# A change to a kernel

A Trainium2 kernel in raw Bass. Each change is traced through the code before it is run; then its result is given, and at the end why.

## The inputs

From the reference program:

~~~python
D_MODEL = 2048
BATCH = 1
SEQ = 256
DEPTH = 2
N_A_LAYERS = DEPTH // 2
N_B_LAYERS = DEPTH - N_A_LAYERS
SSM_GROUP = 16
SSM_GROUPS = D_MODEL // SSM_GROUP
SSM_STATE = 64
SCAN_CHUNK = 128
HEAD_DIM = 128
N_HEADS = D_MODEL // HEAD_DIM
DILATION_CFG = ((128, 1), (512, 4), (2048, 16))
N_GROUPS = len(DILATION_CFG)
ATTN_BLOCK = 128
D_FF = -(-8 * D_MODEL // (3 * 256)) * 256
EPS = 1e-6
RET_HEADS = 6
RET_W = RET_HEADS * HEAD_DIM
RET_CHUNK = 128
DIFF_HEADS = 4
DIFF_QK = HEAD_DIM // 2
DIFF_W = DIFF_HEADS * HEAD_DIM
Q_BLOCK = 128
LRU_W = 768
LRU_BLOCKS = 8
LRU_BW = LRU_W // LRU_BLOCKS
CONV_W = 4
LRU_C = 8.0
D_MIX = RET_W + DIFF_W + LRU_W
SPLIT_SIZES = (RET_W, RET_W, RET_W, RET_W,
               DIFF_W, DIFF_W, DIFF_W, DIFF_W,
               LRU_W, LRU_W)
D_IN = sum(SPLIT_SIZES)
ROPE_THETA = 10000.0
_drawn_inputs = setup_inputs
def setup_inputs(seed=0):
    out = dict(first_inputs(seed))
    for name, value in second_inputs(seed + 1).items():
        if name != "x":
            out[name + "_2"] = value
    return out
def setup_inputs(seed=0):
    import zlib
    import numpy as np
    out = dict(_drawn_inputs(seed))
    spreads = {}
    factors = {'mix_norm': 2.716,
     'ssm_a_re': 200.0,
     'kv_norm': 3.837,
     'k_norm': 8.0,
     'q_norm': 8.0,
     'diff_lambda_k1_2': 3.469,
     'diff_subln_g_2': 15.852,
     'lru_ba_2': 200.0,
     'lru_bx_2': 64.0,
     'lru_conv_b_2': 8.0,
     'lru_wa_2': 2.698,
     'post_norm_g_2': 3.33}
    for name, (base, spread) in spreads.items():
        noise = np.random.default_rng([zlib.crc32(name.encode()), seed]).standard_normal(out[name].shape)
        drawn = base * np.exp(spread * noise) if base else spread * noise
        out[name] = jnp.asarray(drawn.astype(out[name].dtype))
    for name, factor in factors.items():
        out[name] = (out[name] * factor).astype(out[name].dtype)
    return out
~~~

## The kernel

This version passes the check below. Parts that the changes do not touch are left out, as marked.

~~~python
import math
from contextlib import ExitStack
import numpy as np
import concourse.bass as bass
from concourse import mybir
F32 = mybir.dt.float32
F32R = mybir.dt.float32r
BF16 = mybir.dt.bfloat16
I32 = mybir.dt.int32
ALU = mybir.AluOpType
ACT = mybir.ActivationFunctionType
AX = mybir.AxisListType
P = 128
T = 256
TB = T // P
D = 2048
KT = D // P
# ... lines 18 to 24 left out
HEADS, DH = 16, 128
# ... lines 26 to 36 left out
TWO_PI_BELOW = 6.2831850
# ... lines 38 to 59 left out
def plan(w):
# ... lines 61 to 75 left out
    for name, ap, k, panels, cols in table:
        g = Gemm(name, ap, k // (P * CK), panels, cols, chunk0, panel0, uses)
        gemms[name] = g
        chunk0 += g.chunks * panels
# ... lines 80 to 97 stand in the diff
        self.eng, self.sem, self.n = eng, sem, 0
    def link(self, instruction):
        self.n += 1
        instruction.then_inc(self.sem, 1)
        self.eng.wait_ge(self.sem, self.n)
GAINS = ["mix0", "ffn0", "kv", "mix1", "ffn1", "pre0", "pre1", "skip"]
# ... lines 104 to 109 left out
def program(nc, w, c, out):
    G = plan(w)
    with ExitStack() as ctx:
        def sb(name, shape, dt=F32):
            return ctx.enter_context(nc.sbuf_tensor(name, shape, dt))
        def sem(name):
            return ctx.enter_context(nc.semaphore(name))
# ... lines 117 to 121 left out
        gains = sb("gains", [P, len(GAINS), KT])
# ... lines 123 to 128 left out
        ps = ctx.enter_context(nc.psum_tensor("ps", [P, 8, 512], F32))
        def at(kb, name, shape, dt=F32):
            with ExitStack() as scope:
                if kb:
                    scope.enter_context(nc.sbuf_tensor(f"before_{name}", [P, int(kb * KB // 4)], F32))
                return scope.enter_context(nc.sbuf_tensor(name, shape, dt))
        xh = at(0, "x_hi", [P, KT, T], F32R)
        xl = at(16, "x_lo", [P, KT, T], F32R)
# ... lines 137 to 148 left out
        x_tr = sem("x_tr")
# ... lines 150 to 156 left out
        head_link, s5_link = sem("head_link"), sem("s5_link")
# ... lines 158 to 160 left out
        q4 = at(0, "s5_q4", [P, 4, 4, T])
        r_re = at(16, "s5_r_re", [P, 4, T])
        r_im = at(20, "s5_r_im", [P, 4, T])
        cs = at(24, "s5_cs", [P, 2, 2, 4, T])
        p4 = at(40, "s5_p4", [P, 4, 4, T])
        uT = at(56, "s5_uT", [P, KT, T])
        bb_re = at(72, "s5_bb_re", [P, 64, 16])
        bb_im = at(76, "s5_bb_im", [P, 64, 16])
        c_re = at(80, "s5_c_re", [P, KT, 64])
        c_im = at(84, "s5_c_im", [P, KT, 64])
# ... lines 171 to 181 stand in the diff
        a_rows = at(121, "s5_a_rows", [P, P])
        dt_rows = at(121.5, "s5_dt_rows", [64, 2])
        dt_wide = at(122, "s5_dt_wide", [64, 2, 64])
        parity = at(122.5, "s5_parity", [P, 4])
# ... lines 186 to 188 left out
        s5_a_tr, s5_dt_wide, s5_dt_tr = sem("s5_a_tr"), sem("s5_dt_wide"), sem("s5_dt_tr")
        s5_log, s5_exp = sem("s5_log"), sem("s5_exp")
# ... lines 191 to 202 stand in the diff
        qT = at(40, "qT", [P, NG * HEADS, T])
        kT = at(88, "kT", [P, HEADS, T])
        vt = at(104, "v_tok", [P, TB, HEADS * DH])
# ... lines 206 to 211 left out
        slope = at(139.5, "slope", [P, HEADS, NG])
# ... lines 213 to 218 left out
        at_sum, at_qs, at_vs, at_sc, at_bias, at_max = sem("at_sum"), sem("at_qs"), sem("at_vs"), sem("at_sc"), sem("at_bias"), sem("at_max")
        at_exp, at_w, at_pt, at_wt = sem("at_exp"), sem("at_w"), sem("at_pt"), sem("at_wt")
        at_pv, at_oh, at_o = sem("at_pv"), sem("at_oh"), sem("at_o")
# ... lines 222 to 241 left out
        ds = at(127, "dif_s", [P, 2, 2, 384])
# ... lines 243 to 278 left out
        def _(sp):
            sp.dma_start(x[:], w["x"][0].rearrange("(b p) d -> p b d", p=P)).then_inc(x_in, 16)
            sp.dma_start(ident[:], c["ident"]).then_inc(ident_in, 16)
            rows = [w["mix_norm"][0], w["ffn_norm"][0], w["kv_norm"], w["mix_norm"][1], w["ffn_norm"][1],
                    w["pre_norm_g_2"][0], w["pre_norm_g_2"][1], w["ssm_d"][0]]
            for n, row in enumerate(rows):
                sp.dma_start(gain_rows[KT * n:KT * n + KT, :], row.rearrange("(k p) -> k p", p=P)).then_inc(par_in, 16)
            def load(g, q, col):
                for k in range(g.chunks):
                    sp.wait_ge(lo_done, g.chunk(q, k) + 1)
                    sp.dma_start(raw[:, k % RAW], g.w[k * CK * P:(k + 1) * CK * P, bass.ds(col, PANEL)]
                                 .rearrange("(t p) n -> p t n", p=P)).then_inc(raw_ready[k % RAW], 16)
            for g in G.values():
                with sp.Fori(g.first, g.panels // 2 + g.first) as i:
# ... lines 293 to 299 left out
                sp.dma_start(out[0, :, cols].rearrange("(b p) d -> p b d", p=P), x[:, :, cols]).then_inc(out_done, 16)
            sp.wait_ge(out_done, 16 * (D // PANEL))
# ... lines 302 to 308 stand in the diff
            pool.dma_start(a_rows[0:64, :], w["ssm_a_re"][0].rearrange("(j g) p -> j (g p)", g=2)).then_inc(s5_in, 16)
            pool.dma_start(a_rows[64:128, :], w["ssm_a_im"][0].rearrange("(j g) p -> j (g p)", g=2)).then_inc(s5_in, 16)
            pool.dma_start(dt_rows[:], w["ssm_log_dt"][0].rearrange("(j g) -> j g", g=2)).then_inc(s5_in, 16)
            pool.dma_start(tval[:], c["tval"]).then_inc(s5_in, 16)
            pool.dma_start(parity[:], c["parity"]).then_inc(s5_in, 16)
# ... lines 314 to 317 left out
            pool.dma_start(c_im[:], w["ssm_c_im"][0].rearrange("g h p -> (g h) p")
                           .rearrange("(k q) p -> q k p", q=P)).then_inc(s5_in, 16)
# ... lines 320 to 343 stand in the diff
            pool.dma_start(slope[:], c["slope"]).then_inc(at_in, 16)
            pool.dma_start(qkg[:, 0:NG], w["q_norm"][0].rearrange("g e -> e g"),
# ... lines 346 to 350 left out
            def at_queries(h, j):
                pool.wait_ge(at_sc, h + 1)
                pool.tensor_tensor(qst[:, j], qT[:].rearrange("p (g h) t -> p g h t", g=NG)[:, :, bass.ds(h, 1), :]
                                   .rearrange("p g a t -> p g (a t)"),
                                   gqk[:].unsqueeze(2).to_broadcast([P, NG, T]), ALU.mult).then_inc(at_qs, 1)
            def at_values(h, j):
                pool.wait_ge(at_pv, h + 1)
                pool.tensor_copy(vst[:, j], vt[:, :, bass.ds(h * DH, DH)]).then_inc(at_vs, 1)
            def at_sums(h, j):
                pool.wait_ge(at_exp, h + 1)
                pool.wait_ge(at_pt, h + 1)
# ... lines 362 to 364 left out
                for (dst, first), (_, second) in zip(group(0), group(1)):
                    last = pool.tensor_tensor(dst, first, second, ALU.add)
                last.then_inc(at_sum, 1)
                pool.wait_ge(at_sum, h * 2 + 1)
# ... lines 369 to 375 stand in the diff
            pool.dma_start(pos_i[:], w["positions_2"][0].rearrange("(b p) -> p b", p=P)).then_inc(b2_in, 16)
            for l in range(NLAYER2):
# ... lines 378 to 392 left out
        def _(act):
            al = Links(act, act_link)
            def split(g, q, ks):
                for k in ks:
                    act.wait_ge(raw_ready[k % RAW], g.raw_count(q, k))
                    act.wait_ge(chunk_used, g.chunk(q, k) + 1)
                    act.activation(whi[:, k % SPLIT], raw[:, k % RAW], ACT.Copy).then_inc(hi_done, 1)
            def whole_panel(g, q):
                act.wait_ge(chunk_used, g.done(q))
            def gate(g, q, j, func, scaled=True):
                whole_panel(g, q)
                act.wait_ge(evac_done, g.evacuated(q) - 1)
                for b in range(TB):
                    last = act.activation(gbuf[:, b], ps[:, 2 * j + b, :], func,
                                          scale=rstd[:, b:b + 1] if scaled else 1.0)
                last.then_inc(evac_done, 1)
            def store(g, q, j, dst, scaled=False):
                whole_panel(g, q)
                for b in range(TB):
                    last = act.activation(dst[:, b], ps[:, 2 * j + b, :], ACT.Copy,
                                          scale=rstd[:, b:b + 1] if scaled else 1.0)
                last.then_inc(evac_done, 1)
            def raw_heads(g, q, j, n):
                whole_panel(g, q)
                act.wait_ge(head_norm, n + 1)
                for b in range(TB):
                    last = act.activation(gbuf[:, b], ps[:, 2 * j + b, :], ACT.Copy, scale=rstd[:, b:b + 1])
# ... lines 420 to 423 left out
            def hidden_hi(xi, i):
                for u in range(2):
                    act.wait_ge(x_tr, xi * 2 + (u + 3))
                    act.activation(hh[:, bass.ds(i * 4 + 2 * u, 2), :],
                                   ps[:, 4 + u, :].rearrange("p (a t) -> p a t", a=2), ACT.Copy).then_inc(x_hi_done, 1)
            def heads_T(xi, dst, h0):
                for u in range(2):
                    act.wait_ge(x_tr, xi * 2 + (u + 3))
                    act.activation(dst[:, bass.ds(h0 + 2 * u, 2), :],
                                   ps[:, 4 + u, :].rearrange("p (a t) -> p a t", a=2), ACT.Copy).then_inc(x_done, 1)
# ... lines 434 to 442 left out
            def turn_hi(v, u):
                gain = TURNS[v]
                act.wait_ge(tr_ready, 8 * v + u + 1)
                for kk in range(2):
                    kt = 2 * u + kk
                    src = ps[:, 4 + u % 4, kk * T:(kk + 1) * T]
                    dst = uT[:, kt, :] if v == T_MIX0 else xh[:, kt, :]
                    scale = 1.0 if gain is None else gains[:, GAINS.index(gain), kt:kt + 1]
                    last = act.activation(dst, src, ACT.Copy, scale=scale)
# ... lines 452 to 469 left out
            def panels(g, evac, after=None, pending=None, late=None, v=None, mid=None, pending_mid=None):
# ... lines 471 to 484 left out
                if pairs > 2:
                    with act.Fori(1, pairs) as i:
# ... lines 487 to 491 left out
                last = 2 * pairs - 1
                if g.panels % 2:
# ... lines 494 to 501 stand in the diff
            act.activation(gains[:].rearrange("p a k -> p (a k)"), ps[:, 0, 0:P], ACT.Copy).then_inc(gain_ready, 1)
            sums_of_squares(N_MIX0)
            root(N_MIX0)
            for u in range(8):
                turn_hi(T_MIX0, u)
            act.wait_ge(s5_par, 1)
# ... lines 508 to 536 stand in the diff
                act.activation(xh[:, 4 * n:4 * n + 4, :], uT[:, 4 * n:4 * n + 4, :], ACT.Copy).then_inc(s5_gh, 1)
            panels(G["glu"], lambda q, j: gate(G["glu"], q, j, ACT.Sigmoid, False) if j == 0 else None)
            def ffn(layer, v, pending=None):
                g, x0 = G[f"gu{layer}"], (0, 27)[layer]
                def one(i, j):
# ... lines 542 to 551 left out
                with act.Fori(1, g.panels // 2) as i:
# ... lines 553 to 557 left out
            def head_panels(g, n0, dst, **more):
                mid = lambda q, j: head_sd(q + n0)
                evac, after = panels(g, lambda q, j: raw_heads(g, q, j, q + n0),
                                     lambda q, j: heads_T(q + (n0 + 11), dst, q * 4), mid=mid, **more)
                return evac, lambda: mid(g.panels - 1, 1), after
            last_heads, last_root, last_T = head_panels(G["k"], 0, kT, v=T_KV)
            last_v, _ = panels(G["v"], lambda q, j: store(G["v"], q, j, vt[:, :, bass.ds(q * PANEL, PANEL)], True),
# ... lines 565 to 569 left out
            def at_a(h, j):
# ... lines 571 to 576 left out
            def at_b(h, j):
                act.wait_ge(at_pt, h + 3)
                act.wait_ge(at_pv, h + 2)
                act.activation(wT[:], ps[:, 6, 0:384], ACT.Copy).then_inc(at_wt, 1)
            def at_c(h, j):
# ... lines 582 to 588 stand in the diff
                act.wait_ge(rope_ang, 1)
                act.activation(rope_cs[:, 1], rope_t[:, 0], ACT.Sin, scale=TWO_PI_BELOW)
                al.link(act.activation(rope_t[:, 1], rope_t[:, 0], ACT.Abs))
                act.activation(rope_cs[:, 0], rope_t[:, 1], ACT.Sin, bias=half_pi[:],
                               scale=-TWO_PI_BELOW).then_inc(rope_ready, 1)
            last_out = None
            for l in range(NLAYER2):
# ... lines 596 to 601 left out
                last_in, _ = panels(g, lambda q, j: store(g, q, j, proj[:, :, bass.ds(q * PANEL, PANEL)], True),
# ... lines 603 to 608 left out
                for u in range(10):
                    act.wait_ge(a_tr, 10 * l + u + 1)
                    dst = rT[:, 2 * u:2 * u + 2, :] if u < 6 else dT[:, 2 * u - 12:2 * u - 10, :]
                    act.activation(dst, ps[:, 4 + u % 4, :].rearrange("p (a t) -> p a t", a=2),
                                   ACT.Copy).then_inc(a_ev, 1)
                for h in range(RH):
                    act.wait_ge(r_o, RH * l + h + 1)
                    act.activation(tok[:, :, DH * h:DH * h + DH], ps[:, 2 + h % 2, 0:TB * DH]
                                   .rearrange("p (b e) -> p b e", b=TB), ACT.Copy).then_inc(r_ev, 1)
                def d_a(h):
                    act.wait_ge(d_max, DIFH * l + h + 1)
                    for m in range(2):
                        for b, (lo, hi) in enumerate(((0, 128), (128, 384))):
                            n = 2 * m + b
                            last = act.activation(ds[:, h % 2, m, lo:hi], ds[:, h % 2, m, lo:hi], ACT.Exp,
                                                  bias=dnegm[:, n:n + 1], accum_out=dden[:, n:n + 1])
                    last.then_inc(d_exp, 1)
                def d_b(h):
                    act.wait_ge(d_pt, DIFH * l + h + 1)
                    act.activation(dwT[:], ps[:, 0, 0:384], ACT.Copy).then_inc(d_wt, 1)
                    act.wait_ge(d_o, DIFH * l + h + 1)
                    act.activation(tok[:, :, RW + DH * h:RW + DH * h + DH], ps[:, 2 + h % 2, 0:TB * DH]
                                   .rearrange("p (b e) -> p b e", b=TB), ACT.Copy).then_inc(d_ev, 1)
# ... lines 632 to 637 left out
                act.activation(lru_p[:].rearrange("p a n -> p (a n)"), ps[0:LBW, 3, 0:64], ACT.Copy).then_inc(l_par, 1)
                act.wait_ge(l_e, l + 1)
                act.activation(lru_t[:, 1, :], lru_t[:, 0, :], ACT.Exp, scale=-1.0).then_inc(l_e2, 1)
                act.wait_ge(h_done, 5 * l + 1)
                for u in range(4):
                    act.wait_ge(l_xt, 4 * l + u + 1)
                    act.activation(lru_x[:, 2 * u:2 * u + 2, 3:T + 3], ps[0:LBW, 4 + u, :]
                                   .rearrange("p (a t) -> p a t", a=2), ACT.Copy).then_inc(l_x, 1)
# ... lines 646 to 652 left out
                act.activation(lru_y[:], lru_r[:], ACT.Tanh, scale=-1.0).then_inc(l_a, 1)
# ... lines 654 to 658 left out
                def out_panel(q, j, g=g, l=l):
                    cols = bass.ds(q * PANEL, PANEL)
                    store(g, q, j, tok[:, :, cols])
                    act.wait_ge(evac_done, g.evacuated(q))
                    for b in range(TB):
                        act.wait_ge(y_ssq, q * 2 + (8 * l + b))
                        act.activation(junk[:, 0:PANEL], tok[:, b, cols], ACT.Square,
                                       accum_out=y_sums[:, b, bass.ds(q, 1)]).then_inc(y_ssq, 1)
# ... lines 667 to 670 left out
                    act.activation(sdev[:], msq[:], ACT.Sqrt).then_inc(y_sd, 1)
            last_out()
# ... lines 673 to 681 stand in the diff
                for t in range(CK):
                    kt = CK * k + t
# ... lines 684 to 696 left out
            def panels(g, hi=xh, lo=xl, after=None, first=panel):
# ... lines 698 to 702 left out
                if pairs > 2:
                    with pe.Fori(1, pairs) as i:
# ... lines 705 to 711 left out
            def turn_hbuf(xi, ready, count):
                pe.wait_ge(ready, count)
                for u in range(2):
# ... lines 715 to 719 left out
                    last.then_inc(x_tr, 1)
# ... lines 721 to 752 left out
            pe.transpose(ps[:, 1, 0:P], a_rows[:], ident[:]).then_inc(s5_a_tr, 1)
            pe.wait_ge(s5_dt_wide, 1)
# ... lines 755 to 792 stand in the diff
                    chunk(g, 0, 0, k, hi, lo)
            panels(G["glu"], first=after_s5)
            def ffn(layer, v):
# ... lines 796 to 800 left out
                with pe.Fori(1, n) as i:
# ... lines 802 to 821 left out
            def at_scores(h, j):
                pe.wait_ge(at_qs, h + 1)
                pe.wait_ge(at_bias, h + 1)
                for g in range(NG):
                    pe.matmul(ps[:, 3 * j, g * P:g * P + P], qst[:, j, g, 0:P],
                              kT[:, bass.ds(h, 1), 0:P].rearrange("p a t -> p (a t)"), start=True, stop=True)
                for g in range(NG):
                    last = pe.matmul(ps[:, 3 * j + 1 + g // 2, (g % 2) * T:(g % 2) * T + T], qst[:, j, g, P:T],
                                     kT[:, bass.ds(h, 1), :].rearrange("p a t -> p (a t)"), start=True, stop=True)
                last.then_inc(at_sc, 1)
            def at_turn(h, j):
# ... lines 833 to 836 left out
                last.then_inc(at_pt, 1)
            def at_values(h, j):
                pe.wait_ge(at_wt, h + 2)
                pe.wait_ge(at_vs, h + 1)
                pe.wait_ge(at_o, h + 1)
# ... lines 842 to 848 stand in the diff
            for l in range(NLAYER2):
                panels(G[f"in{l}"], first=turned(T_PRE[l]))
# ... lines 851 to 882 left out
                def d_scores(h):
                    if h >= 2:
                        pe.wait_ge(d_m, DIFH * l + h - 1)
                    for m in range(2):
                        rows = slice(64 * m, 64 * m + 64)
                        s = ps[:, 4 + 2 * (h % 2) + m, :]
                        q, k = dT[rows, h, :], dT[rows, DIFH + h, :]
# ... lines 890 to 943 left out
        def _(dve):
            dl = Links(dve, dve_link)
            link = dl.link
            dve.nop().then_inc(lo_done, AHEAD)
            for start, n in ((evac_done, 2), (x_done, 2), (head_norm, 1), (s5_rot, 1), (s5_q, 2), (s5_z, 1),
                             (at_bias, 2), (at_o, 1)):
                dve.nop().then_inc(start, n)
            def split(g, q, ks):
                for k in ks:
                    dve.wait_ge(hi_done, g.chunk(q, k) + 1)
                    dve.wait_ge(chunk_used, g.chunk(q, k) + 1)
                    dve.tensor_tensor(wlo[:, k % SPLIT], raw[:, k % RAW], whi[:, k % SPLIT].bitcast(F32),
                                      ALU.subtract).then_inc(lo_done, 1)
# ... lines 957 to 963 left out
            def residual(g, q, j):
                dve.wait_ge(chunk_used, g.done(q))
                cols = x[:, :, bass.ds(q * PANEL, PANEL)]
                dve.tensor_tensor(cols, panel_ps(j), cols, ALU.add).then_inc(evac_done, 1)
            def hidden_lo(fi, i):
                for u in range(2):
                    dve.wait_ge(x_hi_done, fi * 2 + (u + 1))
                    tiles = bass.ds(i * 4 + 2 * u, 2)
                    dve.tensor_tensor(hl[:, tiles, :], ps[:, 4 + u, :].rearrange("p (a t) -> p a t", a=2),
                                      hh[:, tiles, :].bitcast(F32), ALU.subtract).then_inc(x_done, 1)
# ... lines 974 to 983 left out
            def turn_lo(v, u):
                gain = TURNS[v]
                dve.wait_ge(tr_hi, 8 * v + u + 1)
                for kk in range(2):
                    kt = 2 * u + kk
                    scale = 1.0 if gain is None else gains[:, GAINS.index(gain), kt:kt + 1]
                    last = dve.scalar_tensor_tensor(xl[:, kt, :], ps[:, 4 + u % 4, kk * T:(kk + 1) * T], scale,
                                                    xh[:, kt, :].bitcast(F32), ALU.mult, ALU.subtract)
# ... lines 992 to 1009 left out
            def panels(g, evac, pending=None, late=None, v=None, mid=None, pending_mid=None):
# ... lines 1011 to 1020 left out
                if pairs > 2:
                    with dve.Fori(1, pairs) as i:
# ... lines 1023 to 1032 left out
            def exp_to(dst, src, n, r, e, bits):
                link(dve.tensor_scalar(n, src, 1.0 / math.log(2.0), MAGIC, ALU.mult, ALU.add))
                link(dve.tensor_scalar(n, n, MAGIC, -127.0, ALU.subtract, ALU.max))
# ... lines 1036 to 1041 left out
                link(dve.scalar_tensor_tensor(dst, e, 1.0, bits.bitcast(F32), ALU.add, ALU.mult))
            def turns_of(phi, ang, n):
                link(dve.tensor_scalar(n, ang, 1.0 / (2 * math.pi), MAGIC, ALU.mult, ALU.add))
                link(dve.tensor_scalar(n, n, MAGIC, None, ALU.subtract))
                for part in (C1, C2, C3):
                    link(dve.scalar_tensor_tensor(ang, n, -part, ang, ALU.mult, ALU.add))
                link(dve.tensor_scalar(phi, ang, 1.0 / (2 * math.pi), 0.5, ALU.mult, ALU.min))
                return dve.tensor_scalar(phi, phi, -0.5, None, ALU.max)
            V = lambda n: par[:, n, :]
            dve.wait_ge(s5_in, 16 * 9)
            dve.tensor_copy(dt_wide[:], dt_rows[:].unsqueeze(2).to_broadcast([64, 2, 64])).then_inc(s5_dt_wide, 1)
# ... lines 1053 to 1065 left out
            turns_of(V(8), V(5), V(6)).then_inc(s5_par, 1)
# ... lines 1067 to 1074 left out
            for dst, (a, b), op in ((15, (0, 1), ALU.add), (16, (1, 0), ALU.subtract)):
                x_, y_ = (12, 13) if dst == 15 else (13, 12)
# ... lines 1077 to 1079 left out
                link(dve.tensor_tensor(V(dst), V(17), V(14), ALU.mult))
            wide = lambda n: V(n).unsqueeze(2).to_broadcast([P, 64, 16])
            tmp = whole[:].rearrange("p a t -> p (a t)").rearrange("p (j h) -> p j h", h=16)
            for dst, (m, n), op in ((bb_re, (b_re, b_im), ALU.subtract), (bb_im, (b_im, b_re), ALU.add)):
                link(dve.tensor_tensor(dst[:], m[:], wide(15), ALU.mult))
                link(dve.tensor_tensor(tmp, n[:], wide(16), ALU.mult))
                last = dve.tensor_tensor(dst[:], dst[:], tmp, op)
                if dst is bb_re:
                    link(last)
            last.then_inc(s5_par, 1)
            def s5_round(i, j):
# ... lines 1091 to 1136 stand in the diff
                                  xh[:, 4 * n:4 * n + 4, :].bitcast(F32), ALU.subtract).then_inc(s5_gl, 1)
            def glu(q, j):
# ... lines 1139 to 1143 left out
                cols = x[:, :, bass.ds((q - 1) * (PANEL // 2), PANEL)]
                dve.tensor_tensor(cols, cols, hbuf[:], ALU.add).then_inc(glu_added, 1)
            last_glu = panels(G["glu"], glu)
            def ffn(layer, v, pending):
                g, x0, n = G[f"gu{layer}"], (0, 27)[layer], G[f"gu{layer}"].panels // 2
                def last_product(i):
                    dve.wait_ge(x_tr, i * 2 + (2 * x0))
# ... lines 1151 to 1160 left out
                with dve.Fori(1, n) as i:
# ... lines 1162 to 1167 left out
            def head_squares(g, q, n, xi):
                dve.wait_ge(evac_done, g.evacuated(q))
                dve.wait_ge(x_tr, xi * 2 + 2)
# ... lines 1171 to 1175 left out
            def head_rms(n):
# ... lines 1177 to 1179 left out
                dve.tensor_tensor(by_head(hbuf), by_head(gbuf), hssq[:, 2].unsqueeze(3).to_broadcast([P, TB, 4, DH]),
# ... lines 1181 to 1190 left out
            def at_a(h, j):
                dve.wait_ge(at_sc, h + 3)
                for g in range(NG):
                    for lo, width, src in ((g * P, P, ps[:, 3 * j, g * P:g * P + P]),
                                           (3 * P + g * T, T, ps[:, 3 * j + 1 + g // 2, (g % 2) * T:(g % 2) * T + T])):
                        last = dve.scalar_tensor_tensor(score[:, j, lo:lo + width], dist[:, lo:lo + width],
                                                        slope[:, bass.ds(h, 1), g:g + 1].rearrange("p a b -> p (a b)"),
                                                        src, ALU.mult, ALU.add)
                last.then_inc(at_bias, 1)
            def at_top(h, j):
# ... lines 1201 to 1204 left out
            def at_b(h, j):
# ... lines 1206 to 1213 left out
            def at_c(h, j):
                dve.wait_ge(at_oh, h + 1)
# ... lines 1216 to 1222 stand in the diff
            def angles():
                dve.wait_ge(b2_in, 64)
# ... lines 1225 to 1228 left out
            def lam_of(l, lam_init):
# ... lines 1230 to 1233 left out
                link(dve.tensor_tensor(lam_col, lam_e[:, 0:1], lam_e[:, 1:2], ALU.subtract))
                link(dve.tensor_scalar(lam_col, lam_col, lam_init, None, ALU.add))
                link(dve.tensor_scalar(sub_g[:], sub_g[:], 1.0 - lam_init, None, ALU.mult))
            for l in range(NLAYER2):
# ... lines 1238 to 1244 left out
                for b in range(TB):
                    for col, n, half, first in ((C_RQ, 2 * RH, DH // 2, 0), (C_DQ, 4 * DIFH, DH // 4, 64)):
# ... lines 1247 to 1249 left out
                        cos, sin = (rope_cs[:, k, b, first:first + half].unsqueeze(1).to_broadcast([P, n, half])
                                    for k in range(2))
                        dve.tensor_tensor(t[0], x1, cos, ALU.mult)
                        dve.tensor_tensor(t[1], x2, sin, ALU.mult)
                        dve.tensor_tensor(t[2], x2, cos, ALU.mult)
                        link(dve.tensor_tensor(t[3], x1, sin, ALU.mult))
                        dve.tensor_tensor(x1, t[0], t[1], ALU.subtract)
# ... lines 1257 to 1266 left out
                def d_a(h):
                    dve.wait_ge(d_s, DIFH * l + h + 1)
                    for m in range(2):
                        last = dve.scalar_tensor_tensor(ds[:, h % 2, m, :], ps[:, 4 + 2 * (h % 2) + m, 0:384],
# ... lines 1271 to 1273 left out
                    for m in range(2):
                        for b, (lo, hi) in enumerate(((0, 128), (128, 384))):
                            last = dve.tensor_reduce(dnegm[:, 2 * m + b:2 * m + b + 1], ds[:, h % 2, m, lo:hi],
                                                     AX.X, ALU.max, negate=True)
                    last.then_inc(d_max, 1)
                def d_b(h):
# ... lines 1280 to 1282 left out
                    for b, (lo, hi) in enumerate(((0, 128), (128, 384))):
                        last = dve.tensor_scalar(ds[:, h % 2, 0, lo:hi], ds[:, h % 2, 0, lo:hi], drden[:, b:b + 1],
                                                 None, ALU.mult)
                    link(last)
                    for b, (lo, hi) in enumerate(((0, 128), (128, 384))):
                        last = dve.tensor_scalar(ds[:, h % 2, 1, lo:hi], ds[:, h % 2, 1, lo:hi], dlr[:, b:b + 1],
# ... lines 1289 to 1292 left out
                    dve.tensor_tensor(dw[:], ds[:, h % 2, 0, :], ds[:, h % 2, 1, :], ALU.subtract).then_inc(d_w, 1)
# ... lines 1294 to 1306 left out
                for b in range(TB):
                    last = dve.tensor_tensor(by_head(mixed)[:, b], by_head(mixed)[:, b],
                                             heads2[:, b].unsqueeze(2).to_broadcast([P, RH + DIFH, DH]), ALU.mult)
                last.then_inc(h_done, 1)
                dve.wait_ge(h_done, 5 * l + 1)
                for b in range(TB):
                    dif = tok[:, b, RW:RW + DW].rearrange("p (h e) -> p h e", e=DH)
                    last = dve.tensor_tensor(dif, dif, sub_g[:].unsqueeze(1).to_broadcast([P, DIFH, DH]), ALU.mult)
# ... lines 1315 to 1351 left out
                dve.tensor_tensor(lru_r[:], lru_r[:], tt(5).unsqueeze(2).to_broadcast([LBW, LB, T]), ALU.mult).then_inc(l_la, 1)
# ... lines 1353 to 1367 left out
                def out_panel(q, j, g=g):
                    dve.wait_ge(evac_done, g.evacuated(q))
                    cols = bass.ds(q * PANEL, PANEL)
                    dve.tensor_tensor(yg[:, :, cols], tok[:, :, cols],
                                      post_g[:, cols].unsqueeze(1).to_broadcast([P, TB, PANEL]), ALU.mult).then_inc(yg_done, 1)
# ... lines 1373 to 1388 left out
def tables():
    t = np.arange(T)
    c = {"ident": np.eye(P, dtype=np.float32)}
    c["tval"] = np.broadcast_to(t - P, (P, T)).astype(np.float32)
    rows = np.arange(P)[:, None]
    c["parity"] = np.concatenate([(rows // 16) % 2 == np.arange(2), rows // 64 == np.arange(2)], axis=1).astype(np.float32)
# ... lines 1395 to 1398 left out
    s = np.exp2(-8.0 * np.arange(1, NG * HEADS + 1) / (NG * HEADS)).reshape(HEADS, NG)
    c["slope"] = np.broadcast_to(-s, (P, HEADS, NG)).astype(np.float32)
# ... lines 1401 to 1426 left out
~~~

## The check

Each version is built for the chip and then run in the instruction-level simulator with its race detector on. The run must end, and the outputs must be finite and agree with the reference within bounds. A version can fail by a data race, a semaphore race, a deadlock, NaN or inf, wrong values, a read of memory that it has not written, or a refusal by the build. The simulator fills memory that was never written with NaN and refuses most reads of bytes that still belong to an earlier tile. The race detector takes semaphore waits and drains, with what follows from them, as order. Queue order serves between TensorE's matmuls and transposes, except in the row-tile case below; on another engine it does not order a compute instruction's write after an earlier compute instruction's read, whatever the distance. It also counts as data races, when nothing orders them, two engines on one PSUM bank and 32-partition quadrant, reads included; two matmuls from different row tiles of one tiling mode into one bank and quadrant; and two Pool instructions in which different Q7 cores both read or both write the same 16 partitions, the cores being counted from each operand's start partition. A wait on an engine's compute instruction covers its earlier compute instructions. Most reads of SBUF or PSUM bytes last written under another tensor's name are refused, padding included.

## Change 1, to the kernel above

~~~diff
--- before.py
+++ after.py
@@ -80,18 +80,18 @@
         panel0 += panels
         uses = [u + n * panels for u, n in zip(uses, g.per)]
     return gemms
-def heads_in_turn(eng, steps):
+def in_turn(eng, steps, count=HEADS):
     def edge(n):
         for offset, step in steps:
-            if 0 <= n + offset < HEADS:
+            if 0 <= n + offset < count:
                 step(n + offset, (n + offset) % 2)
     for n in range(-3, 2):
         edge(n)
-    with eng.Fori(1, HEADS // 2 - 2) as i:
+    with eng.Fori(1, count // 2 - 2) as i:
         for j in range(2):
             for offset, step in steps:
                 step(i * 2 + (j + offset), (j + offset) % 2)
-    for n in range(HEADS - 4, HEADS + 2):
+    for n in range(count - 4, count + 2):
         edge(n)
 class Links:
     def __init__(self, eng, sem):
@@ -171,11 +171,11 @@
         turn = at(88, "s5_turn", [P, 2, 4, T])
         whole = at(96, "s5_whole", [P, 4, T])
         tval = at(100, "s5_tval", [P, T])
-        us = at(101, "s5_us", [P, T])
+        us = at(131, "s5_us", [P, 2, T])
         bx = at(102, "s5_bx", [P, 2, 4, 2, 16])
         cx = at(103, "s5_cx", [P, 2, 2, 64])
-        bt = at(104, "s5_bt", [P, 2, P])
-        ct3 = at(105, "s5_ct3", [P, 3, P])
+        bt = at(104, "s5_bt", [P, 2, 2, P])
+        ct3 = at(128, "s5_ct3", [P, 2, 3, P])
         b_re = at(107, "s5_b_re", [P, 64, 16])
         b_im = at(111, "s5_b_im", [P, 64, 16])
         par = at(115, "s5_par", [P, 20, 64])
@@ -191,12 +191,15 @@
         s5_par = sem("s5_par")
         s5_stage = sem("s5_stage")
         s5_tr = sem("s5_tr")
-        s5_bt, s5_ct = sem("s5_bt"), sem("s5_ct")
+        s5_mats = sem("s5_mats")
         s5_b = sem("s5_b")
         s5_rot = sem("s5_rot")
+        s5_add = sem("s5_add")
+        s5_re = sem("s5_re")
         s5_turn, s5_whole, s5_frac = sem("s5_turn"), sem("s5_whole"), sem("s5_frac")
         s5_cs = sem("s5_cs")
         s5_q = sem("s5_q")
+        s5_qp = sem("s5_qp")
         s5_y = sem("s5_y")
         s5_z = sem("s5_z")
         s5_g, s5_gh, s5_gl = sem("s5_g"), sem("s5_gh"), sem("s5_gl")
@@ -302,7 +305,8 @@
         @block.gpsimd
         def _(pool):
             pl = Links(pool, pool_link)
-            pool.nop().then_inc(s5_frac, 1)
+            for start, n in ((s5_frac, 1), (s5_add, 1), (s5_qp, 2)):
+                pool.nop().then_inc(start, n)
             pl.link(pool.memset(half_pi[:], math.pi / 2))
             pool.nop().then_inc(const_ready, 1)
             state_major = lambda a: a[0].rearrange("(j g) p h -> (g p) j h", g=2)
@@ -320,24 +324,27 @@
             pool.wait_ge(s5_in, 16 * 9)
             pool.wait_ge(s5_par, 2)
             pool.wait_ge(tr_hi, 8)
-            def s5_stages(i, par_i):
-                pool.wait_ge(s5_cs, i + 1)
-                pool.tensor_tensor(turn[:, par_i], par[:, 8, bass.ds(i * 4, 4)].unsqueeze(2).to_broadcast([P, 4, T]),
-                                   tval[:].unsqueeze(1).to_broadcast([P, 4, T]), ALU.mult).then_inc(s5_turn, 1)
+            def s5_stages(i, j):
                 pool.wait_ge(s5_tr, i + 1)
                 for n, b in enumerate((bb_re, bb_im)):
                     pool.tensor_tensor(bx[:, n], b[:, bass.ds(i * 4, 4), :].unsqueeze(2).to_broadcast([P, 4, 2, 16]),
                                        parity[:, 2:4].unsqueeze(1).unsqueeze(3).to_broadcast([P, 4, 2, 16]), ALU.mult)
                 for n, cc in enumerate((c_re, c_im)):
-                    pool.tensor_tensor(cx[:, n], cc[:, bass.ds(i, 1), :].to_broadcast([P, 2, 64]),
-                                       parity[:, 0:2].unsqueeze(2).to_broadcast([P, 2, 64]), ALU.mult)
-                pool.wait_ge(s5_b, i + 1)
-                pool.tensor_copy(us[:], uT[:, bass.ds(i, 1), :].rearrange("p a t -> p (a t)")).then_inc(s5_stage, 1)
+                    last = pool.tensor_tensor(cx[:, n], cc[:, bass.ds(i, 1), :].to_broadcast([P, 2, 64]),
+                                              parity[:, 0:2].unsqueeze(2).to_broadcast([P, 2, 64]), ALU.mult)
+                last.then_inc(s5_stage, 1)
+            def s5_fraction(i, j):
                 pool.wait_ge(s5_whole, i + 1)
-                pool.tensor_tensor(turn[:, par_i], turn[:, par_i], whole[:], ALU.subtract).then_inc(s5_frac, 1)
-            with pool.Fori(0, KT // 2) as n:
-                for j in range(2):
-                    s5_stages(n * 2 + j, j)
+                pool.tensor_tensor(turn[:, j], turn[:, j], whole[:], ALU.subtract).then_inc(s5_frac, 1)
+            def s5_rotated_im(i, j):
+                pool.wait_ge(s5_rot, i + 2)
+                pool.tensor_tensor(p4[:, 2], p4[:, 2], p4[:, 3], ALU.subtract).then_inc(s5_add, 1)
+            def s5_re_products(i, j):
+                pool.wait_ge(s5_re, i + 1)
+                pool.wait_ge(s5_y, i + 2)
+                pool.tensor_tensor(q4[:, 2], r_re[:], cs[:, j, 1], ALU.mult)
+                pool.tensor_tensor(q4[:, 0], r_re[:], cs[:, j, 0], ALU.mult).then_inc(s5_qp, 1)
+            in_turn(pool, [(0, s5_rotated_im), (0, s5_re_products), (2, s5_fraction), (3, s5_stages)], KT)
             pool.wait_ge(x_done, 2 * 11 + 2)
             pool.wait_ge(evac_done, G["dn0"].all_evacuated)
             pool.dma_start(dist[:], c["dist"]).then_inc(at_in, 16)
@@ -369,7 +376,7 @@
                 for dst, third in group(2):
                     last = pool.tensor_tensor(dst, dst, third, ALU.add)
                 last.then_inc(at_sum, 1)
-            heads_in_turn(pool, [(3, at_queries), (0, at_sums), (0, at_values)])
+            in_turn(pool, [(3, at_queries), (0, at_sums), (0, at_values)])
             pool.wait_ge(evac_done, G["dn1"].all_evacuated)
             for dst, src in ((decay, c["decay"]), (inv, c["inv"]), (causal, c["causal"])):
                 pool.dma_start(dst[:], src).then_inc(b2_in, 16)
@@ -494,8 +501,8 @@
                     one(g.panels - 1, 0)
                     last = g.panels - 1
                 return (lambda: evac(last, last % 2)), (lambda: after(last, last % 2)) if after else None
-            act.nop().then_inc(s5_cs, 2)
-            act.nop().then_inc(s5_ct, 1)
+            act.nop().then_inc(s5_mats, 1)
+            act.nop().then_inc(s5_cs, 1)
             act.nop().then_inc(at_wt, 1)
             act.wait_ge(const_ready, 1)
             act.wait_ge(gain_tr, 1)
@@ -508,29 +515,33 @@
             act.activation(par[:, 10, :], par[:, 8, :], ACT.Sin, scale=TWO_PI_BELOW).then_inc(s5_exp, 1)
             al.link(act.activation(par[:, 9, :], par[:, 8, :], ACT.Abs))
             act.activation(par[:, 11, :], par[:, 9, :], ACT.Sin, bias=half_pi[:], scale=-TWO_PI_BELOW).then_inc(s5_exp, 1)
+            def s5_turns(i, j):
+                for s in range(4):
+                    last = act.activation(turn[:, j, s], tval[:], ACT.Copy, scale=par[:, 8, bass.ds(i * 4 + s, 1)])
+                last.then_inc(s5_turn, 1)
             def s5_trig(i, j):
                 act.wait_ge(s5_frac, i + 2)
                 act.wait_ge(s5_q, i + 1)
+                act.wait_ge(s5_qp, i + 1)
                 act.activation(cs[:, j, 1], turn[:, j], ACT.Sin, scale=TWO_PI_BELOW)
+                act.wait_ge(s5_cs, i + 1)
                 act.activation(absf[:], turn[:, j], ACT.Abs).then_inc(act_link, 1)
                 act.wait_ge(act_link, i + 2)
                 act.activation(cs[:, j, 0], absf[:], ACT.Sin, bias=half_pi[:], scale=-TWO_PI_BELOW).then_inc(s5_cs, 1)
-            def s5_mats(i):
+            def s5_matrices(i, j):
                 act.wait_ge(s5_tr, i + 2)
                 act.wait_ge(s5_b, i + 1)
-                act.activation(bt[:], ps[:, 4, 0:2 * P].rearrange("p (a t) -> p a t", a=2), ACT.Copy).then_inc(s5_bt, 1)
                 act.wait_ge(s5_y, i + 1)
-                act.activation(ct3[:, 0, :], ps[:, 4, 2 * P:3 * P], ACT.Copy)
-                act.activation(ct3[:, 1:3, :], ps[:, 4, 2 * P:4 * P].rearrange("p (a t) -> p a t", a=2),
-                               ACT.Copy, scale=-1.0).then_inc(s5_ct, 1)
+                act.activation(us[:, j], uT[:, bass.ds(i, 1), :].rearrange("p a t -> p (a t)"), ACT.Copy)
+                act.activation(bt[:, j], ps[:, 4, 0:2 * P].rearrange("p (a t) -> p a t", a=2), ACT.Copy)
+                act.activation(ct3[:, j, 0, :], ps[:, 4, 2 * P:3 * P], ACT.Copy)
+                act.activation(ct3[:, j, 1:3, :], ps[:, 4, 2 * P:4 * P].rearrange("p (a t) -> p a t", a=2),
+                               ACT.Copy, scale=-1.0).then_inc(s5_mats, 1)
             assert al.n == 1
-            with act.Fori(0, KT // 2) as n:
-                for j in range(2):
-                    s5_trig(n * 2 + j, j)
-                    s5_mats(n * 2 + j)
+            in_turn(act, [(2, s5_turns), (1, s5_trig), (2, s5_matrices)], KT)
             al.n += KT
-            act.wait_ge(s5_z, KT + 1)
             for n in range(4):
+                act.wait_ge(s5_z, 4 * n + 5)
                 act.activation(uT[:, 4 * n:4 * n + 4, :], uT[:, 4 * n:4 * n + 4, :], ACT.Gelu_apprx_tanh).then_inc(s5_g, 1)
             for n in range(4):
                 act.wait_ge(s5_g, n + 1)
@@ -582,7 +593,7 @@
                 act.wait_ge(at_pv, h + 3)
                 act.activation(xh[:, bass.ds(h, 1), :].rearrange("p a t -> p (a t)"), ps[:, 7, 0:T],
                                ACT.Copy).then_inc(at_oh, 1)
-            heads_in_turn(act, [(-1, at_b), (-2, at_c), (1, at_a)])
+            in_turn(act, [(-1, at_b), (-2, at_c), (1, at_a)])
             panels(G["o"], lambda q, j: None)
             ffn(1, T_FFN1)
             def rope_tables():
@@ -673,9 +684,8 @@
         @block.tensor
         def _(pe):
             pe.nop().then_inc(chunk_used, SPLIT)
-            for start in (s5_tr, s5_b, s5_y):
-                pe.nop().then_inc(start, 1)
-            for start in (x_tr, at_sc, at_pt, at_pv):
+            pe.nop().then_inc(s5_tr, 1)
+            for start in (s5_b, s5_y, x_tr, at_sc, at_pt, at_pv):
                 pe.nop().then_inc(start, 2)
             def chunk(g, q, j, k, hi, lo):
                 pe.wait_ge(lo_done, g.chunk(q, k) + (AHEAD + 1))
@@ -755,38 +765,32 @@
             pe.transpose(ps[:, 2, 0:64], dt_wide[:].rearrange("p a b -> p (a b)"), ident[0:64, 0:64]).then_inc(s5_dt_tr, 1)
             for u in range(8):
                 turn_unit(T_MIX0, u)
-            def s5_in_products(i):
+            def s5_transposes(i, j):
                 pe.wait_ge(s5_stage, i + 1)
-                pe.wait_ge(s5_ct, i + 1)
+                pe.wait_ge(s5_mats, i + 1)
                 mats = [bx[:, 0].rearrange("p a g h -> p (a g h)"), bx[:, 1].rearrange("p a g h -> p (a g h)"),
                         cx[:, 0].rearrange("p g h -> p (g h)"), cx[:, 1].rearrange("p g h -> p (g h)")]
                 for n, m in enumerate(mats):
                     last = pe.transpose(ps[:, 4, n * P:n * P + P], m, ident[:])
                 last.then_inc(s5_tr, 1)
-                pe.wait_ge(s5_bt, i + 1)
+            def s5_in_products(i, j):
+                pe.wait_ge(s5_mats, i + 2)
                 pe.wait_ge(s5_rot, i + 1)
                 for s in range(4):
                     rows = slice(32 * s, 32 * s + 32)
                     for m in range(2):
-                        last = pe.matmul(ps[:, s, m * T:m * T + T], bt[rows, m, :], us[rows, :], start=True, stop=True)
+                        last = pe.matmul(ps[:, s, m * T:m * T + T], bt[rows, j, m, :], us[rows, j, :], start=True, stop=True)
                 last.then_inc(s5_b, 1)
-            def s5_outputs(i):
+            def s5_outputs(i, j):
                 pe.wait_ge(s5_q, i + 3)
-                pe.wait_ge(s5_ct, i + 2)
+                pe.wait_ge(s5_qp, i + 3)
                 pe.wait_ge(s5_z, i + 1)
                 for s in range(4):
                     rows = slice(32 * s, 32 * s + 32)
                     for n, m in enumerate((0, 1, 2, 2)):
-                        last = pe.matmul(ps[rows, 5, 0:T], ct3[:, m, rows], q4[:, n, s, :], start=n == 0, stop=n == 3)
+                        last = pe.matmul(ps[rows, 5, 0:T], ct3[:, j, m, rows], q4[:, n, s, :], start=n == 0, stop=n == 3)
                 last.then_inc(s5_y, 1)
-            s5_in_products(0)
-            with pe.Fori(0, KT // 2 - 1) as n:
-                for j in range(2):
-                    s5_in_products(n * 2 + (j + 1))
-                    s5_outputs(n * 2 + j)
-            s5_in_products(KT - 1)
-            s5_outputs(KT - 2)
-            s5_outputs(KT - 1)
+            in_turn(pe, [(2, s5_transposes), (1, s5_in_products), (0, s5_outputs)], KT)
             def after_s5(g, q, j, hi, lo):
                 for k in range(g.chunks):
                     pe.wait_ge(s5_gl, k // 2 + 1)
@@ -842,7 +846,7 @@
                 o = ps[:, 7, 0:T]
                 pe.matmul(o, vst[:, j, 0, :], wT[:, 0:T], start=True, stop=False)
                 pe.matmul(o[:, P:T], vst[:, j, 1, :], wT[:, T:T + P], start=False, stop=True).then_inc(at_pv, 1)
-            heads_in_turn(pe, [(2, at_scores), (-1, at_values), (0, at_turn)])
+            in_turn(pe, [(2, at_scores), (-1, at_values), (0, at_turn)])
             pe.wait_ge(at_o, HEADS + 1)
             panels(G["o"])
             ffn(1, T_FFN1)
@@ -1091,46 +1095,40 @@
                 dve.wait_ge(s5_turn, i + 1)
                 dve.wait_ge(s5_frac, i + 1)
                 dve.tensor_scalar(whole[:], turn[:, j], MAGIC, MAGIC, ALU.add, ALU.subtract).then_inc(s5_whole, 1)
-            def s5_states(i, j, ahead=True, behind=True):
+            def s5_rotate(i, j):
                 cos, sin = cs[:, j, 0], cs[:, j, 1]
-                dve.wait_ge(s5_cs, i + 3)
-                dve.wait_ge(s5_b, i + 2)
+                dve.wait_ge(s5_cs, i + 2)
+                dve.wait_ge(s5_b, i + 3)
+                dve.wait_ge(s5_add, i + 1)
                 in_re, in_im = ps[:, 0:4, 0:T], ps[:, 0:4, T:2 * T]
+                dve.tensor_tensor(p4[:, 2], in_im, cos, ALU.mult)
+                dve.tensor_tensor(p4[:, 3], in_re, sin, ALU.mult)
                 dve.tensor_tensor(p4[:, 0], in_re, cos, ALU.mult)
-                dve.tensor_tensor(p4[:, 1], in_im, sin, ALU.mult)
-                dve.tensor_tensor(p4[:, 2], in_im, cos, ALU.mult)
-                dve.tensor_tensor(p4[:, 3], in_re, sin, ALU.mult).then_inc(s5_rot, 1)
-                if ahead:
-                    s5_round(i + 1, 1 - j)
-                dve.wait_ge(s5_rot, i + 2)
-                dve.tensor_tensor(p4[:, 0], p4[:, 0], p4[:, 1], ALU.add)
-                dve.tensor_tensor(p4[:, 2], p4[:, 2], p4[:, 3], ALU.subtract).then_inc(s5_link, 1)
-                dve.wait_ge(s5_link, i * 2 + 1)
+                dve.tensor_tensor(p4[:, 1], in_im, sin, ALU.mult).then_inc(s5_rot, 1)
+            def s5_scan(i, j, part, dst):
                 for s in range(4):
                     mag = par[:, 4, bass.ds(i * 4 + s, 1)].to_broadcast([P, T])
-                    for part, dst in ((0, r_re), (2, r_im)):
-                        last = dve.tensor_tensor_scan(dst[:, s, :], mag, p4[:, part, s, :], 0.0, ALU.mult, ALU.add)
-                last.then_inc(s5_link, 1)
+                    last = dve.tensor_tensor_scan(dst[:, s, :], mag, p4[:, part, s, :], 0.0, ALU.mult, ALU.add)
+                return last
+            def s5_states(i, j):
+                dve.wait_ge(s5_rot, i + 2)
+                dve.tensor_tensor(p4[:, 0], p4[:, 0], p4[:, 1], ALU.add).then_inc(s5_link, 1)
+                dve.wait_ge(s5_link, i * 2 + 1)
+                dve.wait_ge(s5_qp, i + 2)
+                s5_scan(i, j, 0, r_re).then_inc(s5_re, 1)
+                dve.wait_ge(s5_add, i + 2)
+                s5_scan(i, j, 2, r_im).then_inc(s5_link, 1)
                 dve.wait_ge(s5_link, i * 2 + 2)
-                dve.wait_ge(s5_y, i + 1)
-                dve.tensor_tensor(q4[:, 0], r_re[:], cos, ALU.mult)
-                dve.tensor_tensor(q4[:, 1], r_im[:], sin, ALU.mult)
-                dve.tensor_tensor(q4[:, 2], r_re[:], sin, ALU.mult)
-                dve.tensor_tensor(q4[:, 3], r_im[:], cos, ALU.mult).then_inc(s5_q, 1)
-                if behind:
-                    s5_skip(i - 1)
-            def s5_skip(i):
                 dve.wait_ge(s5_y, i + 2)
+                dve.tensor_tensor(q4[:, 1], r_im[:], cs[:, j, 1], ALU.mult)
+                dve.tensor_tensor(q4[:, 3], r_im[:], cs[:, j, 0], ALU.mult).then_inc(s5_q, 1)
+            def s5_skip(i, j):
+                dve.wait_ge(s5_y, i + 3)
                 u = uT[:, bass.ds(i, 1), :].rearrange("p a t -> p (a t)")
                 dve.scalar_tensor_tensor(u, u, gains[:, GAINS.index("skip"), bass.ds(i, 1)], ps[:, 5, 0:T],
                                          ALU.mult, ALU.add).then_inc(s5_z, 1)
-            s5_round(0, 0)
-            s5_states(0, 0, behind=False)
-            with dve.Fori(0, KT // 2 - 1) as n:
-                for j in range(2):
-                    s5_states(n * 2 + (j + 1), 1 - j)
-            s5_states(KT - 1, 1, ahead=False)
-            s5_skip(KT - 1)
+            dve.wait_ge(s5_par, 2)
+            in_turn(dve, [(0, s5_rotate), (0, s5_states), (2, s5_round), (-1, s5_skip)], KT)
             for n in range(4):
                 dve.wait_ge(s5_gh, n + 1)
                 dve.tensor_tensor(xl[:, 4 * n:4 * n + 4, :], uT[:, 4 * n:4 * n + 4, :],
@@ -1216,7 +1214,7 @@
                 flat = lambda t: t[:, bass.ds(h, 1), :].rearrange("p a t -> p (a t)")
                 dve.tensor_tensor(flat(xl), ps[:, 7, 0:T], flat(xh).bitcast(F32), ALU.subtract).then_inc(at_o, 1)
             at_base = dl.n
-            heads_in_turn(dve, [(1, at_a), (-2, at_c), (1, at_top), (0, at_b)])
+            in_turn(dve, [(1, at_a), (-2, at_c), (1, at_top), (0, at_b)])
             dl.n += HEADS
             last_o = panels(G["o"], lambda q, j: residual(G["o"], q, j))
             last_x = ffn(1, T_FFN1, last_o)
~~~

### Trace

1. The hunks in order.
 - `in_turn` gains `count`.
 - `us` becomes [P,2,T] at 131, `bt` [P,2,2,P] at 104, `ct3` [P,2,3,P] at 128.
 - `s5_mats` replaces `s5_bt`/`s5_ct`; `s5_add`, `s5_re`, `s5_qp` are new.
 - Pool: start counts; `turn` products and `us` copy removed; the imaginary rotation sum and two `q4` products added.
 - ACT: `s5_turns`, `s5_trig`, `s5_matrices`, and Gelu waits per four tiles.
 - PE: transposes, in-products and outputs split; `s5_b`, `s5_y` start at 2.
 - DVE: rotate, scans, states, skip, round; a wait on `s5_par`.
 - Attention calls are renamed only.

2. Loop coverage with count 16: edges n=-3..1, Fori i=1..5 gives n=2..11, edges 12..17. Offset 3 covers 0 (n=-3) to 15 (n=12); offset -1 covers 0 (n=1) to 15 (n=16). In the loop, indices stay between 1 and 14. Each step runs 16 times, with slot parity equal to index parity. Attention keeps HEADS=16, so it is unchanged.

3. Space. `bt` is 2 KiB, 104 to 106; the old `ct3` has left 105, and `b_re` begins at 107. `ct3` is 3 KiB, 128 to 131; `us` is 2 KiB, 131 to 133. `par` ends at 120, `parity` is at 122.5. Lines 186 to 188 are left out, so the neighbour below 128 is not visible. The overlay reaches at least 139.5 (`slope`), so no growth of the overlay is visible. `us`, `bt`, `ct3` are written whole by ACT before PE reads them.

4. Does ACT's `s5_turns(0)` read ready data? `tval` arrives under `s5_in`; DVE waits for 144 before raising `s5_par` to 1, and ACT has waited for 1. `par` slot 8 is what that increment publishes. `scale` is a [P,1] pointer, legal on ScalarE. The product is tval times the same column as Pool formed.

5. Does `turns(i)` overwrite `turn[:, j]` under a reader? The earlier readers are `trig(i-2)`'s Sin and Abs on the same queue, where order alone does not serve. `trig(i-2)` ends with `act.wait_ge(act_link, i)`, met by its Abs: the link starts at 1 (`assert al.n == 1`) and each trig adds one. That covers Abs and the Sin before it. `fraction(i-2)` and `round(i-2)` precede through `s5_frac`. For i=2, `trig(0)` at n=-1 waits for 2, and `turns(2)` follows at n=0. Closed.

6. `trig(i)`: `s5_frac` i+2 means fraction(i) (start 1). `s5_q` and `s5_qp` i+1 mean states and re-products of i-2 (start 2), so `cs[:, j]` has no reader left, rotate(i-2) being earlier on DVE than that `s5_q` increment. `absf` was read by the cos Sin of i-1; `act.wait_ge(s5_cs, i + 1)` with start 1 is precisely that increment. Rotate waits `s5_cs` i+2, trig(i).

7. Transposes and matrices.
 - `stages(i)` waits `s5_tr` i+1, transposes(i-1): `bx`, `cx` free.
 - `transposes(i)` waits `s5_stage` i+1 and `s5_mats` i+1, matrices(i-1): bank 4 read out.
 - `matrices(i)` waits `s5_tr` i+2, `s5_b` i+1 (in-products i-2) and `s5_y` i+1 (outputs i-2), which frees the two-slot `us`, `bt`, `ct3`.
 - Its read of `uT`, written by ACT's own `turn_hi`, is ordered: `s5_tr` 2 needs Pool's first stage, behind `pool.wait_ge(tr_hi, 8)`. That wait also frees bank 4.

8. PSUM. `in_products(i)` waits `s5_mats` i+2 and `s5_rot` i+1, rotate(i-1), which frees banks 0 to 3. Row tile s writes bank s alone, so no two row tiles meet in a bank and quadrant. `outputs` uses all rows and column tiles in bank 5, each quadrant its own group. `outputs(i+1)` waits `s5_z` i+2, skip(i), and skip(i) waits `s5_y` i+3, outputs(i). No second engine overlaps.

9. `p4`. Rotate(i) waits `s5_add` i+1, Pool's sum of i-1. DVE's own reads of `p4` in i-1 are covered by `s5_link` i*2 in states(i-1), raised by the imaginary scan. Pool's sum waits `s5_rot` i+2, raised on the last of the four products; a wait covers earlier ones. The real add waits the same count; the real scan waits `s5_link` i*2+1; the imaginary scan waits `s5_add` i+2. Two link increments per trip match the constants.

10. Could the imaginary scan overwrite `r_im` while DVE's products of i-1 read it? `dve.wait_ge(s5_rot, i + 2)` waits for rotate(i), later on DVE than those products, so they are covered. `r_re` is read only by Pool; `s5_qp` i+2 is re-products(i-1). Pool's read waits `s5_re` i+1, with start 0.

11. `q4`. Both writers wait `s5_y` i+2, outputs(i-1); outputs(i) waits `s5_q` and `s5_qp` i+3. Slots 0,2 are r_re times cos, sin; 1,3 are r_im times sin, cos, as the removed lines had them. Pool's work is all SBUF with all operands on 128 partitions, so each Q7 core stays on its own 16.

12. Is there a cycle? At n=0 ACT does turns(2), trig(1), then matrices(2), which waits `s5_y` 3, outputs(0). That needs states(0) and re-products(0), which need trig(0), in-products(0) and Pool's sum(0), none behind matrices(2). At n=1, outputs(1) needs skip(0), behind round(3), which needs turns(3) after matrices(2), and fraction(2) from Pool's n=0. Transposes(3) needs matrices(2) and stages(3); stages(3) waits transposes(2). All are earlier. A middle trip n=6 repeats this with every index raised. At n=16 only skip(15) remains, on `s5_y` 18 = 2+16, reached.

13. The tail. Gelu n waits `s5_z` 4n+5, skip(4n+3): 5, 9, 13, 17. The writes of `xh` over `q4` come after all four, hence after 17 and all outputs. `al.n += KT` gives 17, matching the link. `whole` served as `tmp`; the added `dve.wait_ge(s5_par, 2)` orders that before round(0).

14. No fault was found. The riskiest new access is ACT's overwrite of `turn[:, j]` with no wait of its own; `act.wait_ge(act_link, i + 2)` in the trig two tiles earlier closes it. What remains is the unseen placement around 128 to 133. The forecast is that the version passes.

Verdict before the run: it passes the check (chance of passing: 88 in 100).

### Result

The version passed the check.

## Why change 1 passed

A near version failed with a data race:

~~~text
RaceCondition: Single-core race (core 0)
WRITE(x_hi) without proper synchronization with prior op WRITE(s5_q4) which is Pool instruction #140, but this WRITE is only synchronized with Pool instructions through #137.
Prior Instruction I-2596 :  PL TensorTensor out=[dt.float32@s5_q4_set:[[4096, 128], [1, 1024]]] in=[dt.float32@s5_r_re_set:[[1024, 128], [1, 1024]], dt.float32@s5_cs_set:[[4096, 128], [1, 1024]]] op=AluOpType.mult  update:S[s5_qp]++1
Current Instruction I-3066 : ACT Activation wait:S[s5_g]>=1 out=[dt.float32r@x_hi_set:[[4096, 128], [1, 1024]]] in=[dt.float32@s5_uT_set:[[4096, 128], [1, 1024]], 0, 1, 0] func=ActivationFunctionType.Copy  update:S[s5_gh]++1
~~~

From that version to this one:

~~~diff
--- before.py
+++ after.py
@@ -544,4 +544,5 @@
                 act.wait_ge(s5_z, 4 * n + 5)
                 act.activation(uT[:, 4 * n:4 * n + 4, :], uT[:, 4 * n:4 * n + 4, :], ACT.Gelu_apprx_tanh).then_inc(s5_g, 1)
+            for n in range(4):
                 act.wait_ge(s5_g, n + 1)
                 act.activation(xh[:, 4 * n:4 * n + 4, :], uT[:, 4 * n:4 * n + 4, :], ACT.Copy).then_inc(s5_gh, 1)
@@ -790,5 +791,5 @@
                         last = pe.matmul(ps[rows, 5, 0:T], ct3[:, j, m, rows], q4[:, n, s, :], start=n == 0, stop=n == 3)
                 last.then_inc(s5_y, 1)
-            in_turn(pe, [(1, s5_in_products), (2, s5_transposes), (0, s5_outputs)], KT)
+            in_turn(pe, [(2, s5_transposes), (1, s5_in_products), (0, s5_outputs)], KT)
             def after_s5(g, q, j, hi, lo):
                 for k in range(g.chunks):
@@ -1128,5 +1129,5 @@
                                          ALU.mult, ALU.add).then_inc(s5_z, 1)
             dve.wait_ge(s5_par, 2)
-            in_turn(dve, [(0, s5_rotate), (2, s5_round), (0, s5_states), (-1, s5_skip)], KT)
+            in_turn(dve, [(0, s5_rotate), (0, s5_states), (2, s5_round), (-1, s5_skip)], KT)
             for n in range(4):
                 dve.wait_ge(s5_gh, n + 1)
~~~

The likeliest place to break was the tail. `xh` begins at KiB 0, where `q4` lies, and each copy to `xh[:, 4 * n:4 * n + 4, :]` covers one 4 KiB slot of `q4`. Change 1 replaces the single wait for `KT + 1` with `act.wait_ge(s5_z, 4 * n + 5)`, that is 5, 9, 13, 17. The copies stay safe because they form a second loop, after the wait for 17. With `s5_z` starting at 1, 17 means skip(15), which waits for `s5_y` 18, outputs(15). Those wait for `s5_qp` 18, Pool's products of tile 15.

The near version put Gelu and copy in one loop. Its first copy waited on `s5_z` only for 5, skip(3), and through the `s5_qp` wait of trig(15) ACT knew Pool's `q4` products only through tile 13. The message names that pair: ACT's Copy to `x_hi`, with `wait:S[s5_g]>=1`, against Pool #140, whose operands and `s5_qp` update match the `q4[:, 0]` product. Order reached only #137. The tile is likely 14.

The deciding rule comes from the check and the message: a write over another engine's earlier write needs semaphore order. The kernel before the change waited for `KT + 1` ahead of everything.

On a chip. No chip run of this version is shown, and a pass in the simulator leaves that open.

The trace in hindsight. The forecast was right. Step 13 decided it: "after all four, hence after 17 and all outputs", where 17 = 4*3+5 is skip(15). Step 3 left the neighbours of 128 to 133 open because placement lines are left out; the pass settles that for this check. Step 7's claim that `tr_hi` 8 frees bank 4 also rests on left-out lines, as the increment of `tr_hi` is not printed.

To carry over. When one wait before a loop is split into per-part waits, check separately every write in that loop that lands on memory shared with another buffer, and find which wait covers that buffer's last writers and readers.
